# A change to a kernel

A Trainium2 kernel in Tile. Each change is traced through the code before it is run; then its result is given, and at the end why.

## The inputs

From the reference program:

~~~python
D_MODEL = 1024
BATCH = 1
SEQ = 256
DEPTH = 2
D_MIX = D_MODEL
D_RG = D_MIX // 2
RG_BLOCKS = 8
RG_BLOCK_W = D_RG // RG_BLOCKS
CONV_W = 4
RG_C = 8.0
GLA_HEADS = 4
GLA_VD = D_MIX - D_RG
GLA_KD = GLA_VD // 2
GLA_DK = GLA_KD // GLA_HEADS
GLA_DV = GLA_VD // GLA_HEADS
GLA_RANK = 16
GLA_TAU = 16.0
GLA_CHUNK = 64
D_IN = 2 * D_RG + 2 * GLA_KD + 2 * GLA_VD + GLA_RANK
D_FF = 2816
N_EXPERTS = 8
TOP_K = 2
N_DENSE = (DEPTH + 1) // 2
N_MOE = DEPTH // 2
EPS = 1e-6
CHUNK = 64
Q_BLOCK = 128
MLA_HEADS = 8
Q_LORA = 384
KV_LORA = 256
QK_NOPE = 64
QK_ROPE = 32
V_HEAD = 64
ROPE_THETA = 10000.0
MLSTM_HEADS = 8
MLSTM_HEAD_DIM = 64
MLSTM_W = MLSTM_HEADS * MLSTM_HEAD_DIM
MLSTM_CONV = 4
FFN_CONV = 3
MLA_W = MLA_HEADS * V_HEAD
IN_SIZES = (Q_LORA, KV_LORA, QK_ROPE,
            MLSTM_W, MLSTM_W, MLSTM_W, MLSTM_W,
            MLSTM_HEADS, MLSTM_HEADS,
            D_MODEL, D_MODEL)
IN_COLS = sum(IN_SIZES)
_drawn_inputs = setup_inputs
def setup_inputs(seed=0):
    out = dict(first_inputs(seed))
    for name, value in second_inputs(seed + 1).items():
        if name != "x":
            out[name + "_2"] = value
    return out
def setup_inputs(seed=0):
    import zlib
    import numpy as np
    out = dict(_drawn_inputs(seed))
    spreads = {}
    factors = {'rg_conv_b': 4.186,
     'rg_ba': 8.0,
     'rg_bx': 8.0,
     'gla_bg': 3.702,
     'gla_norm_g': 3.716,
     'norm_mix_w_2': 8.0,
     'q_norm_w_2': 8.0,
     'kv_norm_w_2': 8.0,
     'mlstm_conv_b_2': 64.0,
     'mlstm_head_norm_w_2': 8.0,
     'norm_ffn_w_2': 5.994,
     'ffn_conv_b_2': 6.382,
     'final_norm_w_2': 8.128}
    for name, (base, spread) in spreads.items():
        noise = np.random.default_rng([zlib.crc32(name.encode()), seed]).standard_normal(out[name].shape)
        drawn = base * np.exp(spread * noise) if base else spread * noise
        out[name] = __import__('jax').numpy.asarray(drawn.astype(out[name].dtype))
    for name, factor in factors.items():
        out[name] = (out[name] * factor).astype(out[name].dtype)
    return out
~~~

## The kernel

This version passes the check below. Parts that the changes do not touch are left out, as marked.

~~~python
# ... lines 1 to 4 stand in the diff
F32 = mybir.dt.float32
F32R = mybir.dt.float32r
I32 = mybir.dt.int32
U32 = mybir.dt.uint32
AF = mybir.ActivationFunctionType
ALU = mybir.AluOpType
AX = mybir.AxisListType
PSUM = bass.MemoryType.PSUM
P = 128
D = 1024
S = 256
KC = 8
EPS = 1e-6
DFF = 2816
NEXP = 8
# ... lines 20 to 26 stand in the diff
def constants():
    blocks, off = [], 0
    def put(name, a):
        nonlocal off
        full = np.zeros((P, a.shape[1]), np.float32)
        full[: a.shape[0]] = a
        CONST_COLS[name] = (off, a.shape[1])
        off += a.shape[1]
        blocks.append(full)
# ... lines 36 to 39 left out
    same = (i[:, None] // 64) == (i[None, :] // 64)
# ... lines 41 to 43 left out
    put("slots", np.tile(i[None, :] + 1, (P, 1)))
    put("experts", np.tile(np.arange(8)[None, :], (P, 1)))
# ... lines 46 to 58 left out
    first = (i % 32) < 16
    put("sgn_q", np.where(first, 1.0, -1.0)[:, None])
    put("sgn_k", np.where((i < 96) == first, -1.0, 1.0)[:, None])
    return np.concatenate(blocks, 1).astype(np.float32)
constants()
NCONST = sum(n for _, n in CONST_COLS.values())
class Kern:
    KP = 2
    def __init__(self, tc, A, out, ctx, dbg=None):
# ... lines 68 to 72 left out
        self.xp = pool("acts", bufs=1)
        self.ps = pool("psum", bufs=4, space=PSUM)
        self.uid = 0
        self.extra, self.turn, self.ahead = None, 0, []
    def nm(self, s):
        self.uid += 1
        return f"{s}_{self.uid}"
    def t(self, pool, shape, tag, dt=F32, bufs=None):
        kw = {} if bufs is None else {"bufs": bufs}
# ... lines 82 to 87 stand in the diff
    def tick(self):
        self.credit += self.rate
        while self.credit >= 1:
            self.credit -= 1
            if next(self.ada_it, "end") == "end":
                self.rate = self.credit = 0
    def stage(self, shape):
        n = NWS + (NEXTRA if self.extra else 0)
        self.turn = (self.turn + 1) % n
# ... lines 97 to 99 left out
    def halves(self, shape):
        return [self.t(self.wp, shape, n, F32R, NWH) for n in ("wh", "wl")]
    def wload(self, src, kc, n):
        if self.ahead:
            return self.ahead.pop(0)
        self.tick()
        f = self.stage((P, kc, n))
        h, l = self.halves((P, kc, n))
        self.nc.sync.dma_start(out=f, in_=src.rearrange("(k p) n -> p k n", p=P))
        self.nc.scalar.copy(h, f)
        self.nc.vector.tensor_tensor(l, f, h, ALU.subtract)
        return h, l
    def pieces(self, src, nk, c0, n):
        k = 0
        while k < nk:
            kc = min(self.KP * 512 // n, nk - k)
            h, l = self.wload(src[k * P:(k + kc) * P, c0:c0 + n], kc, n)
            for j in range(kc):
                yield k + j, h[:, j], l[:, j]
            k += kc
    def mm3(self, out, a, b, start, stop):
        mm = self.nc.tensor.matmul
        mm(out, lhsT=a[0], rhs=b[0], start=start, stop=False)
        mm(out, lhsT=a[0], rhs=b[1], start=False, stop=False)
        mm(out, lhsT=a[1], rhs=b[0], start=False, stop=stop)
    def wstat(self, src, c0, n, hT, nk=KC, tag="mm"):
        nt = n // P
        banks = [self.bank(tag, (P, 2, S)) for _ in range((nt + 1) // 2)]
        for k, wh, wl in self.pieces(src, nk, c0, n):
            for c in range(nt):
                cs = slice(c * P, (c + 1) * P)
                last = k == nk - 1 and (c % 2 == 1 or c == nt - 1)
                self.mm3(banks[c // 2][:, c % 2], (wh[:, cs], wl[:, cs]),
                         (hT[0][:, k, :], hT[1][:, k, :]), k == 0 and c % 2 == 0, last)
        return banks
    def xstat(self, src, c0, n, hT, nk=KC, tag="mm"):
        banks = [self.bank(tag) for _ in range(2)]
        for k, wh, wl in self.pieces(src, nk, c0, n):
            for t in range(2):
                ts = slice(t * P, (t + 1) * P)
                self.mm3(banks[t][:, :n], (hT[0][:, k, ts], hT[1][:, k, ts]), (wh, wl), k == 0, k == nk - 1)
        return banks
    def split(self, h, l, src):
        self.nc.scalar.copy(h, src)
        self.nc.vector.tensor_tensor(l, src, h, ALU.subtract)
    def split_scaled(self, h, l, src, w):
        self.nc.scalar.activation(h, src, AF.Copy, scale=w)
        self.nc.vector.scalar_tensor_tensor(l, src, w, h, op0=ALU.mult, op1=ALU.subtract)
    def transpose(self, out, in_):
        n = in_.shape[0]
        self.nc.tensor.transpose(out, in_, self.ident[:n, :n])
    def setup(self):
# ... lines 152 to 164 left out
        self.rp = self.ctx.enter_context(self.tc.tile_pool(name="rows", bufs=2))
        def columns(specs, tag, eng, pre=None):
            total = sum(n for _, _, n in specs)
            rows = self.t(self.rp, (P, P), "rows")
            r = 0
            for _, ap, n in specs:
                eng.dma_start(out=rows[r:r + n, :], in_=ap)
                r += n
            if pre is not None:
                pre()
            ps = self.bank("mm")
            self.transpose(ps[:, :total], rows[:total, :])
            cols = self.t(self.cp, (P, total), tag)
            nc.vector.tensor_copy(cols, ps[:, :total])
            r = 0
            for name, _, n in specs:
                self.col[name] = cols[:, r:r + n]
                r += n
# ... lines 183 to 189 left out
        self.XT = self.t(self.xp, (P, KC, S), "XT")
        def load_x():
# ... lines 192 to 196 left out
            columns([(("ada_b", 0), v(A["ada_b"][0]), 48), (("ada_b", 1), v(A["ada_b"][1]), 48),
                     (("norm_mix_g", 0), v(A["norm_mix_g"][0]), 8), (("norm_mix_g", 1), v(A["norm_mix_g"][1]), 8)],
                    "cols_b", nc.sync)
            for b in range(4):
                ps = self.bank("mm", (P, 2, S))
# ... lines 202 to 205 left out
                nc.scalar.copy(self.XT[:, 2 * b:2 * b + 2], ps)
        self.load_x = load_x
        def soon():
            specs = []
            for i in range(2):
# ... lines 211 to 213 left out
                specs.append((("rg_conv_w", i), v2(A["rg_conv_w"][i]), 16))
            columns(specs, "cols_1", nc.scalar)
# ... lines 216 to 220 left out
        self.rw = self.t(self.cp, (P, KC, NEXP), "rw")
        def later():
            nc.gpsimd.dma_start(out=self.rw, in_=A["router_w"][0].rearrange("(k p) e -> p k e", p=P))
            specs = []
            for i in range(2):
# ... lines 226 to 228 left out
                specs.append((("mlstm_conv_w_2", i), v2(A["mlstm_conv_w_2"][i]), 32))
            columns(specs, "cols_2", nc.gpsimd)
            columns([(("ada_b", 2), v(A["ada_b_2"][0]), 48), (("ada_b", 3), v(A["ada_b_2"][1]), 48),
                     ("final_g", v(A["final_g"]), 8), ("final_norm_w_2", v(A["final_norm_w_2"]), 8)], "cols_3", nc.gpsimd)
            for i in range(2):
                columns([(("ffn_conv_w_2", i, 0), v(A["ffn_conv_w_2"][i, 0]), 44),
                         (("ffn_conv_w_2", i, 1), v(A["ffn_conv_w_2"][i, 1]), 44)], f"cols_f{i}a", nc.gpsimd)
                columns([(("ffn_conv_w_2", i, 2), v(A["ffn_conv_w_2"][i, 2]), 44),
                         (("ffn_conv_b_2", i), v(A["ffn_conv_b_2"][i]), 44)], f"cols_f{i}b", nc.gpsimd)
        self.later = later
    def operand(self, shape=(P, 4, S)):
        return [self.t(self.xp, shape, "y4", F32R, 4) for _ in range(2)]
    def scr(self, shape, dt=F32):
        return self.t(self.xp, shape, "nrm", dt, 6)
    def softplus8(self, pool, lam):
        nc = self.nc
        n = lam.shape[1]
        tmp = [self.t(pool, (P, n), f"sp{j}") for j in range(6)]
        z, w, w2, acc, m, r = tmp
        nc.scalar.activation(z, lam, AF.Abs)
        nc.scalar.activation(z, z, AF.Exp, scale=-1.0)
# ... lines 250 to 252 left out
        nc.vector.tensor_tensor(w2, w, w, ALU.mult)
        nc.vector.memset(acc, 1.0 / 17)
        for d in (15, 13, 11, 9, 7, 5, 3, 1):
            nc.vector.tensor_tensor(acc, acc, w2, ALU.mult)
# ... lines 257 to 259 left out
        nc.vector.tensor_scalar(acc, acc, 2.0, None, op0=ALU.mult)
        nc.vector.tensor_tensor(acc, acc, m, ALU.add)
        res = self.t(self.cp, (P, n), self.nm("sp8"))
        nc.vector.tensor_scalar(res, acc, 8.0, None, op0=ALU.mult)
        return res
    def ada_unit(self, i, grp):
# ... lines 266 to 268 left out
        acc = self.t(self.xp, (P, D), "ada", bufs=2)
        for k in range(KC):
            f = self.stage((P, D))
            nc.sync.dma_start(out=f, in_=w[k * P:(k + 1) * P, grp * D:(grp + 1) * D])
            cc = c[:, k:k + 1]
            if k == 0:
                nc.vector.tensor_scalar(acc, f, cc, None, op0=ALU.mult)
            else:
# ... lines 277 to 284 stand in the diff
        nc = self.nc
        i, grp, acc = self.ada_open
        self.ada_open = None
        li = i % 2
        ps = self.bank("mm")
        for k in range(KC):
            nc.tensor.matmul(ps[:, k:k + 1], lhsT=acc[:, k * P:(k + 1) * P], rhs=self.one_col,
                             start=(k == 0), stop=(k == KC - 1))
        m = self.modcol(i, grp)
        nc.vector.tensor_tensor(m, ps[:, :KC], self.col["ada_b", i][:, grp * 8:grp * 8 + 8], ALU.add)
        if grp in (1, 4):
            g = self.col[(("norm_mix_g", "norm_ffn_g") if i < 2 else ("norm_mix_w_2", "norm_ffn_w_2"))[grp // 4], li]
            nc.vector.scalar_tensor_tensor(m, m, 1.0, g, op0=ALU.add, op1=ALU.mult)
    def ada_all(self, start=0):
        self.mod = [self.t(self.cp, (P, 48), f"modt{i}") for i in range(4)]
# ... lines 300 to 306 stand in the diff
    def need(self, i, *grps):
        while not {(i, g) for g in grps} <= self.ada_done:
            next(self.ada_it, None)
        if self.ada_open is not None and self.ada_open[:2] in {(i, g) for g in grps}:
            self.ada_finish()
    def rstd(self, ss, n, count, tag="rstd"):
        nc = self.nc
        v = self.t(self.xp, (P, n), tag + "v", bufs=4)
        nc.vector.tensor_scalar(v, ss, 1.0 / count, EPS, op0=ALU.mult, op1=ALU.add)
        r = self.t(self.xp, (P, n), tag, bufs=4)
        nc.gpsimd.tensor_tensor(r, v, self.nhalf[:, :n], ALU.pow)
        return r
    def token_rms(self):
        nc = self.nc
        ps = self.bank("mm")
        for k in range(KC):
            sq = self.t(self.xp, (P, S), "sq", bufs=3)
            nc.scalar.activation(sq, self.XT[:, k], AF.Square)
            for t in range(2):
                nc.tensor.matmul(ps[:, t:t + 1], lhsT=sq[:, t * P:(t + 1) * P], rhs=self.one_col,
                                 start=(k == 0 and t == 0), stop=(k == KC - 1 and t == 1))
        return self.rstd(ps[:, 0:2], 2, D, tag="rstd2")
# ... lines 329 to 332 left out
    def bcast(self, r):
        nc = self.nc
        ps = self.bank("mm")
# ... lines 336 to 339 left out
    def double_norm(self, g, gsc):
        nc = self.nc
        w = self.t(self.cp, (P, KC, 2), "onesg")
        nc.vector.memset(w[:, :, 0], 1.0)
        nc.vector.tensor_tensor(w[:, :, 1], g, g, ALU.mult)
        gg = self.t(self.cp, (P, KC), "gscg")
        nc.vector.tensor_tensor(gg, g, gsc, ALU.mult)
        ps = self.bank("mm", (P, 2, 2))
        for k in range(KC):
            sq = self.t(self.xp, (P, S), "sq", bufs=3)
            nc.scalar.activation(sq, self.XT[:, k], AF.Square)
            for t in range(2):
                nc.tensor.matmul(ps[:, :, t], lhsT=sq[:, t * P:(t + 1) * P], rhs=w[:, k],
                                 start=(k == 0 and t == 0), stop=(k == KC - 1 and t == 1))
        v1, v2 = self.t(self.xp, (P, 2), "ss1", bufs=1), self.t(self.xp, (P, 2), "ss2", bufs=1)
        nc.vector.tensor_scalar(v1, ps[:, 0], 1.0 / D, EPS, op0=ALU.mult, op1=ALU.add)
        nc.vector.scalar_tensor_tensor(v2, v1, EPS * D, ps[:, 1], op0=ALU.mult, op1=ALU.add)
        r1, r2 = [self.t(self.xp, (P, 2), "rstd2", bufs=4) for _ in range(2)]
        nc.vector.tensor_scalar(v2, v2, 1.0 / D, None, op0=ALU.mult)
# ... lines 359 to 361 left out
        def apply():
            for k in range(KC):
                nc.vector.scalar_tensor_tensor(self.XT[:, k], self.XT[:, k], g[:, k:k + 1], rb1, op0=ALU.mult, op1=ALU.mult)
        return gg, rb2, apply
    def norm_mod(self, sh, gsc, rb=None):
        nc = self.nc
        rb = self.token_rstd() if rb is None else rb
        h = self.t(self.xp, (P, KC, S), "hTh", F32R)
        l = self.t(self.xp, (P, KC, S), "hTl", F32R)
        for q in range(2):
            f = self.scr((P, 4, S))
            for j in range(4):
                k = q * 4 + j
                nc.vector.scalar_tensor_tensor(f[:, j], self.XT[:, k], gsc[:, k:k + 1], rb, op0=ALU.mult, op1=ALU.mult)
                nc.scalar.activation(h[:, k], f[:, j], AF.Identity, bias=sh[:, k:k + 1])
                nc.vector.scalar_tensor_tensor(l[:, k], f[:, j], sh[:, k:k + 1], h[:, k], op0=ALU.add, op1=ALU.subtract)
        return h, l
    def residual(self, acc, gate):
        for k in range(KC):
            self.nc.vector.scalar_tensor_tensor(self.XT[:, k], acc[k // 2][:, k % 2], gate[:, k:k + 1], self.XT[:, k],
                                                op0=ALU.mult, op1=ALU.add)
    def final_norm(self, g, dst=None):
        nc = self.nc
        rb = self.token_rstd()
        for k in range(KC):
# ... lines 387 to 401 left out
    def down(self, acc, src, r0, nk, aT, first, last):
        for k in range(0, nk, self.KP):
            kc = min(self.KP, nk - k)
            for n in range(2):
                wh, wl = self.wload(src[r0 + k * P:r0 + (k + kc) * P, n * 512:(n + 1) * 512], kc, 512)
                for c in range(4):
                    cs = slice(c * P, (c + 1) * P)
# ... lines 409 to 412 left out
    def hybrid(self, i, hT, mp):
        nc, A, col = self.nc, self.A, self.col
        w_in = A["w_in"][i]
        T = lambda shape, tag, dt=F32, bufs=None: self.t(mp, shape, tag, dt, bufs)
# ... lines 417 to 432 left out
        ps = self.bank("acc")
# ... lines 434 to 437 left out
        ps = self.bank("acc", (P, 2, S))
# ... lines 439 to 445 left out
        nc.scalar.activation(ax, ax, AF.Exp, scale=-1.0)
        nc.scalar.activation(ax, ax, AF.Ln, bias=self.one_col)
# ... lines 448 to 455 left out
        nc.scalar.activation(e1, d1, AF.Exp, scale=1.0 / 16)
        nc.scalar.activation(e2, d1, AF.Exp, scale=-1.0 / 16)
        nc.scalar.activation(e3, B, AF.Exp, scale=1.0 / 16)
        nc.scalar.activation(d2, d2, AF.Exp, scale=1.0 / 16)
# ... lines 460 to 485 left out
        ps = self.bank("acc", (P, 4, P))
# ... lines 487 to 491 left out
        st = {}
# ... lines 493 to 561 left out
        nc.scalar.activation(a_, r_, AF.Exp, scale=-1.0)
# ... lines 563 to 578 left out
    def swiglu(self, hT, fp):
        nc, A = self.nc, self.A
        w1, w3, w2 = A["ffn_w1"][0], A["ffn_w3"][0], A["ffn_w2"][0]
        groups = [(g * 512, min(512, DFF - g * 512)) for g in range((DFF + 511) // 512)]
        acc = None
        pend = None
        for c0, n in groups + [(None, 0)]:
            cur = None
            if c0 is not None:
                h1 = self.wstat(w1, c0, n, hT)
# ... lines 589 to 593 left out
                h3 = self.wstat(w3, c0, n, hT)
                aH, aL = self.operand((P, n // P, S))
# ... lines 596 to 598 left out
                cur = (c0, n, aH, aL)
            if acc is None:
                acc = self.acc_banks()
            if pend is not None:
                p0, pn, pH, pL = pend
                self.down(acc, w2, p0, pn // P, (pH, pL), p0 == 0, p0 + pn == DFF)
            pend = cur
        return acc
    def router_prep(self, sh, gsc):
        nc, rw = self.nc, self.rw
        rwg, rc = self.t(self.cp, (P, KC, NEXP), "rwg"), self.t(self.cp, (P, NEXP), "rc")
        nc.vector.tensor_tensor(rwg, rw, gsc[:, :, None].to_broadcast([P, KC, NEXP]), ALU.mult)
        ps = self.bank("mm")
        for k in range(KC):
            nc.tensor.matmul(ps[:, :NEXP], lhsT=sh[:, k:k + 1].to_broadcast([P, P]), rhs=rw[:, k],
                             start=(k == 0), stop=(k == KC - 1))
        nc.vector.tensor_copy(rc, ps[:, :NEXP])
        return rwg, rc
    def moe(self, sh, gsc, router, pools, mid):
        nc, A = self.nc, self.A
        w1, w3, w2 = A["moe_w1"][0], A["moe_w3"][0], A["moe_w2"][0]
        gate = self.modcol(1, 5)
        mo, ep, experts = pools
        T = lambda shape, tag, dt=F32, bufs=None: self.t(mo, shape, tag, dt, bufs)
        ss = T((P, 2, 2), "ss")
        rows = {}
        for q in range(2):
            for t in range(2):
                ps = rows[t, q] = self.bank("mm")
                for j in range(4):
                    self.transpose(ps[:, j * P:(j + 1) * P], self.XT[:, q * 4 + j, t * P:(t + 1) * P])
                sq = self.t(self.xp, (P, 512), "tmp", bufs=1)
                nc.scalar.activation(sq, ps, AF.Square, accum_out=ss[:, t, q:q + 1])
        rwg, rc = router
        ps = self.bank("acc", (P, 2, NEXP))
        for k in range(KC):
            for t in range(2):
                nc.tensor.matmul(ps[:, t], lhsT=self.XT[:, k, t * P:(t + 1) * P], rhs=rwg[:, k],
                                 start=(t == 0 and k == 0), stop=(t == 1 and k == KC - 1))
        total = T((P, 2), "total")
        nc.vector.tensor_tensor(total, ss[:, :, 0], ss[:, :, 1], ALU.add)
        r = self.rstd(total, 2, D, tag="rstd2")
        lg = T((P, 2, NEXP), "lg")
# ... lines 642 to 649 left out
        sel, gates, oh = T((P, 2, NEXP), "sel"), T((P, 2, NEXP), "gates"), T((P, 2, NEXP), "oh")
        ids = self.c["experts"][:, None, :].to_broadcast([P, 2, NEXP])
        nc.vector.tensor_tensor(sel, ids, mf[:, :, 0:1].to_broadcast([P, 2, NEXP]), ALU.is_equal)
        nc.vector.tensor_tensor(oh, ids, mf[:, :, 1:2].to_broadcast([P, 2, NEXP]), ALU.is_equal)
        both = T((P, 2, NEXP), "both")
        nc.vector.tensor_tensor(both, sel, oh, ALU.add)
        ps = self.bank("acc", (P, 2, NEXP))
# ... lines 657 to 659 left out
        pos = T((P, 2, NEXP), "pos")
        placed = nc.vector.scalar_tensor_tensor(pos, ps, 1.0, both, op0=ALU.add, op1=ALU.mult).ins
        htH, htL = (self.t(self.xp, (P, 2, D), n, F32R) for n in ("hTh", "hTl"))
        for (t, q), ps in rows.items():
            cs = slice(q * 512, (q + 1) * 512)
            self.split(htH[:, t, cs], htL[:, t, cs], ps)
        with self.tc.issue_after(placed):
# ... lines 667 to 671 left out
            nc.vector.tensor_tensor(ex, ex, rs, ALU.mult)
            for t in range(2):
                nc.vector.tensor_scalar(gates[:, t], sel[:, t], rs[:, t:t + 1], None, op0=ALU.mult)
                nc.vector.scalar_tensor_tensor(gates[:, t], oh[:, t], ex[:, t:t + 1], gates[:, t], op0=ALU.mult, op1=ALU.add)
        ps = self.bank("acc")
        for t in range(2):
            nc.tensor.matmul(ps[:, :NEXP], lhsT=self.ones, rhs=both[:, t], start=(t == 0), stop=(t == 1))
        cnt, cnti = T((P, 1), "cnt"), T((P, 1), "cnti", I32)
# ... lines 680 to 813 stand in the diff
                    nc.sync.dma_start(out=w[:, :, :n], in_=src.rearrange("(k p) n -> p k n", p=P))
                    return w
                for c0, n in groups:
                    out = []
                    for w in (w1, w3):
                        ps = self.bank("mm")
                        for k in range(0, KC, 2):
                            wt = load(w[e][k * P:(k + 2) * P, c0:c0 + n], n)
                            for j in range(2):
                                nc.tensor.matmul(ps[:, :n], lhsT=x[:, k + j], rhs=wt[:, j, :n],
                                                 start=(k + j == 0), stop=(k + j == KC - 1))
                        out.append(ps)
                    s = self.t(fp, (P, 512), "fs")
                    nc.scalar.activation(s[:, :n], out[0][:, :n], AF.Silu)
                    nc.vector.tensor_tensor(s[:, :n], out[1][:, :n], s[:, :n], ALU.mult)
                    ps = self.bank("mm", (P, 4, P))
                    nk = n // P
                    for j in range(nk):
                        self.transpose(ps[:, j], s[:, j * P:(j + 1) * P])
                    a = self.t(fp, (P, 4, P), "fa")
                    nc.vector.tensor_copy(a[:, :nk], ps[:, :nk])
                    for k in range(0, nk, 2):
                        for h in range(2):
                            wt = load(w2[e][c0 + k * P:c0 + (k + 2) * P, h * 512:(h + 1) * 512], 512)
# ... lines 838 to 853 stand in the diff
        nc.vector.tensor_scalar(ang, pf, C["inv"], None, op0=ALU.mult)
        magic = 12582912.0
        res = []
        for phase in (0.0, 0.25):
            n, r = (b1[:, 2], b2[:, 0]) if phase else (b2[:, 1], b2[:, 2])
            nc.vector.tensor_scalar(n, ang, 1.0 / TWO_PI, phase, op0=ALU.mult, op1=ALU.add)
            nc.vector.tensor_scalar(n, n, magic, None, op0=ALU.add)
            nc.vector.tensor_scalar(n, n, -magic, None, op0=ALU.add)
# ... lines 862 to 872 left out
            res.append(r)
        sn, cs = res
        nc.vector.tensor_copy(self.rot["c"], cs)
        nc.vector.tensor_scalar(self.rot["s"], sn, C["sgn_k"], None, op0=ALU.mult)
        nc.vector.tensor_copy(self.rot["q"][64:96], cs[64:96])
        nc.vector.tensor_scalar(self.rot["q"][96:128], sn[96:128], C["sgn_q"][96:128], None, op0=ALU.mult)
    def chan_norm(self, F, n, count, w, H, L):
        nc = self.nc
        sq = self.scr((P, n, S))
        nc.scalar.activation(sq, F, AF.Square)
        ps = self.bank("acc")
# ... lines 884 to 890 left out
        self.split(H, L, F)
    def mixer2(self, i, hT, mp):
        nc, A, col = self.nc, self.A, self.col
        w_in = A["w_in_2"][i]
        T = lambda shape, tag, dt=F32, bufs=None: self.t(mp, shape, tag, dt, bufs)
        E8 = lambda dt=F32: T((P, 8, S), "e8", dt, 4)
        E4 = lambda shape, dt=F32: self.t(self.xp, shape, "nrm", dt, 6)
        gb = T((40, 1), "gb")
        gw = self.stage((P, KC, 40))
# ... lines 900 to 904 left out
        gh, gl = self.halves((P, KC, 40))
        self.split(gh, gl, gw)
        pgate = self.bank("acc")
        for k in range(KC):
            self.mm3(pgate[:40, :S], (gh[:, k], gl[:, k]), (hT[0][:, k], hT[1][:, k]), k == 0, k == KC - 1)
        b1 = self.wstat(w_in, 0, 512, hT)
        Fq, Fk = E4((P, 3, S)), E4((P, 2, S))
        (qH, qL), (vH, vL) = self.operand((P, 3, S)), self.operand((P, 2, S))
        nc.scalar.copy(Fq[:, 0:2], b1[0])
        nc.vector.tensor_copy(Fq[:, 2], b1[1][:, 0])
        nc.vector.tensor_copy(Fk[:, 0], b1[1][:, 1])
        b2 = self.wstat(w_in, 512, 256, hT)
        kr = E4((32, S))
        nc.scalar.copy(Fk[:, 1], b2[0][:, 0])
        nc.vector.tensor_copy(kr, b2[0][:32, 1])
# ... lines 920 to 924 left out
        def conv(g):
            bs = self.wstat(w_in, 672 + g * 512, 512, hT)
            for b in range(2):
                for j in range(2):
                    c = g * 4 + b * 2 + j
                    nc.scalar.activation(mqk[:, c], bs[b][:, j], AF.Identity, bias=cb[:, c:c + 1], scale=cw[:, 24 + c:25 + c])
                for j in range(2):
                    c = g * 4 + b * 2 + j
                    x, u = bs[b][:, j], mqk[:, c]
# ... lines 934 to 940 left out
        G, R = E4((8, 4, S)), E4((8, 4, S))
        ig, lf, Bc, Mx = G[:, 0], G[:, 1], G[:, 2], G[:, 3]
        tmp, mn = R[:, 0], R[:, 1]
# ... lines 944 to 946 left out
        nc.scalar.activation(tmp, tmp, AF.Exp, scale=-1.0)
        nc.scalar.activation(tmp, tmp, AF.Ln, bias=self.one_col[:8])
# ... lines 949 to 955 left out
        for n in range(4):
            cs = slice(n * 64, (n + 1) * 64)
# ... lines 958 to 960 left out
        wi, fl, ws, nM = R[:, 0], R[:, 1], R[:, 2], R[:, 3]
# ... lines 962 to 967 left out
        ps = self.bank("acc", (P, 2, 4, 8))
# ... lines 969 to 974 left out
        ps = self.bank("acc", (P, 4, 4))
# ... lines 976 to 1001 left out
        for g in range(2):
            wh, wl = self.wload(A["w_ukv_2"][i][:, g * 512:(g + 1) * 512], 2, 512)
            for b in range(2):
                ps = self.bank("acc", (P, 2, S))
                for hh in range(2):
                    cs = slice((b * 2 + hh) * P, (b * 2 + hh + 1) * P)
# ... lines 1008 to 1020 left out
        ps = self.bank("acc", (P, 2, S))
# ... lines 1022 to 1096 left out
        st = [T((P, 4, 65), f"st{n}") for n in range(3)]
# ... lines 1098 to 1111 left out
        for t in range(2):
# ... lines 1113 to 1132 left out
            for q in range(2):
                pi = self.bank("acc", (P, 4, 65))
                r = slice(q * 64, q * 64 + 64)
                for n in (2 * t, 2 * t + 1):
                    half = slice((n % 2) * 64, (n % 2) * 64 + 64)
# ... lines 1138 to 1165 left out
            for c in range(4):
                self.split_scaled(ylH[:, c, ts], ylL[:, c, ts], ps[:, c], hw[:, c:c + 1])
        gm = E8()
        for g in range(2):
            bs = self.wstat(w_in, 2736 + g * 512, 512, hT)
            for b in range(2):
                nc.scalar.activation(gm[:, g * 4 + b * 2:g * 4 + b * 2 + 2], bs[b], AF.Sigmoid)
        for g in range(2):
            bs = self.wstat(A["w_br_mla_2"][i], g * 512, 512, (ymH, ymL), nk=4)
            for b in range(2):
                c = slice(g * 4 + b * 2, g * 4 + b * 2 + 2)
                nc.vector.tensor_tensor(gm[:, c], bs[b], gm[:, c], ALU.mult)
        mgs = []
        for g in range(2):
# ... lines 1180 to 1183 left out
            mgs.append(mg)
        mH, mL = E8(F32R), E8(F32R)
        for g in range(2):
            mg = mgs[g]
            bs = self.wstat(A["w_br_mlstm_2"][i], g * 512, 512, (ylH, ylL), nk=4)
            for b in range(2):
                c = slice(g * 4 + b * 2, g * 4 + b * 2 + 2)
                nc.vector.tensor_tensor(mg[:, b * 2:b * 2 + 2], bs[b], mg[:, b * 2:b * 2 + 2], ALU.mult)
                nc.vector.tensor_tensor(gm[:, c], gm[:, c], mg[:, b * 2:b * 2 + 2], ALU.add)
                self.split(mH[:, c], mL[:, c], gm[:, c])
        acc = self.acc_banks()
        self.down(acc, A["w_out_2"][i], 0, 8, (mH, mL), True, True)
        return acc
    def conv_ffn(self, i, hT, fp):
        nc, A, col = self.nc, self.A, self.col
        wu, wd = A["ffn_w_up_2"][i], A["ffn_w_down_2"][i]
        groups = [(g * 512, min(512, DFF - g * 512)) for g in range((DFF + 511) // 512)]
        taps = [col["ffn_conv_w_2", i, j] for j in range(3)]
        cb = col["ffn_conv_b_2", i]
        acc, pend = None, None
        def conv(c0, n, tile):
            banks = self.wstat(wu, c0, n, hT)
            for b in range((n // P + 1) // 2):
                cs = range(2 * b, min(2 * b + 2, n // P))
                for c in cs:
                    k = c0 // P + c
                    nc.scalar.activation(tile[:, c], banks[b][:, c % 2], AF.Identity, bias=cb[:, k:k + 1],
                                         scale=taps[2][:, k:k + 1])
                for c in cs:
                    k = c0 // P + c
# ... lines 1214 to 1218 left out
        for c0, n in groups + [(None, 0)]:
            cur = None
            if c0 is not None:
                ua = self.t(fp, (P, n // P, S), "ua", bufs=2)
                uv = self.t(fp, (P, n // P, S), "uv", bufs=2)
                conv(c0, n, ua)
                nc.scalar.activation(ua, ua, AF.Gelu_apprx_tanh)
                conv(DFF + c0, n, uv)
                aH, aL = self.operand((P, n // P, S))
                nc.vector.tensor_tensor(ua, ua, uv, ALU.mult)
                self.split(aH, aL, ua)
                cur = (c0, n, aH, aL)
            if acc is None:
                acc = self.acc_banks()
            if pend is not None:
                p0, pn, pH, pL = pend
                self.down(acc, wd, p0, pn // P, (pH, pL), p0 == 0, p0 + pn == DFF)
            pend = cur
        return acc
    def run(self, stop=None, block2_only=False):
        A = self.A
        self.setup()
        self.ada_done = set()
        self.ada_open = None
        self.rate = self.credit = 0
        self.ada_it = self.ada_all(2 if block2_only else 0)
        self.load_x()
        rb = self.token_rstd()
        if block2_only:
            self.soon()
            self.later()
        moe, experts = ExitStack(), ExitStack()
        for i in range(0 if not block2_only else 2, 2):
            self.need(i, 0, 1)
            hT = self.norm_mod(self.modcol(i, 0), self.modcol(i, 1), rb=rb if i == 0 else None)
# ... lines 1254 to 1256 left out
            with self.tc.tile_pool(name=f"mix{i}", bufs=1) as mp:
                rg, gl = self.hybrid(i, hT, mp)
            if i == 1:
                mo = moe.enter_context(self.tc.tile_pool(name="moe", bufs=1))
                ep = experts.enter_context(self.tc.tile_pool(name="experts", bufs=2))
# ... lines 1262 to 1265 left out
            if i == 1:
                self.extra, self.turn, self.rate = ep, TURN, 0
                ahead = [self.wload(A[w][0][0][k * P:(k + 2) * P, :512], 2, 512) for w, k in PRE]
# ... lines 1269 to 1275 left out
                self.later()
            self.need(i, 3, 4)
            if i == 0:
                self.rate = RATES[1]
                hT = self.norm_mod(self.modcol(i, 3), self.modcol(i, 4))
                with self.tc.tile_pool(name=f"ffn{i}", bufs=1) as fp:
                    acc = self.swiglu(hT, fp)
                    self.need(i, 5)
                    self.residual(acc, self.modcol(i, 5))
            else:
                self.need(i, 5)
                self.need(2, 0, 1)
                self.rate = 0
                self.moe(self.modcol(i, 3), self.modcol(i, 4), router, (mo, ep, experts), mid=self.rotary)
                moe.close()
            if stop == f"xf{i}":
                return
        if stop == "x1":
            self.final_norm(self.col["final_g"])
            return
        for i in range(2, 4):
            self.need(i, 0, 1)
            if i == 2 and not block2_only:
# ... lines 1299 to 1306 left out
            with self.tc.tile_pool(name=f"mix{i}", bufs=1) as mp:
# ... lines 1308 to 1315 left out
            with self.tc.tile_pool(name=f"ffn{i}", bufs=1) as fp:
                acc = self.conv_ffn(i - 2, hT, fp)
# ... lines 1318 to 1322 left out
def build(tc, A, out, dbg=None, stop=None):
    with ExitStack() as ctx:
# ... lines 1325 to 1327 left out
def kernel(**inputs):
    import concourse.bacc as bacc
    import concourse.tile as tile
    from concourse.bass_utils import run_bass_kernel_spmd
# ... lines 1332 to 1337 left out
    out = nc.dram_tensor("out_0_dram", (1, S, D), F32, kind="ExternalOutput").ap()
# ... lines 1339 to 1342 left out
~~~

## The check

Each version is built for the chip and then run in the instruction-level simulator with its race detector on. The run must end, and the outputs must be finite and agree with the reference within bounds. A version can fail by a data race, a semaphore race, a deadlock, NaN or inf, wrong values, a read of memory that it has not written, or a refusal by the build. The simulator fills memory that was never written with NaN and refuses most reads of bytes that still belong to an earlier tile. Tile gives a tile its slot at its first write; tiles of one tag take their slots in the order in which the code first writes them, while other ready work may be reordered; a deadlock over slots is found when the kernel is built.

## Change 1, to the kernel above

~~~diff
--- before.py
+++ after.py
@@ -1,4 +1,4 @@
-from contextlib import ExitStack, nullcontext
+from contextlib import ExitStack, contextmanager
 import numpy as np
 import concourse.bass as bass
 from concourse import mybir
@@ -20,7 +20,8 @@
 TWO_PI = 6.283185307179586
 CONST_COLS = {}
 TURN = 13
-COLL = 2560
+LA = 5
+ORD = [mybir.EngineType.Activation, mybir.EngineType.DVE, mybir.EngineType.PE]
 PRE = [('moe_w1',0),('moe_w1',2),('moe_w1',4),('moe_w1',6),('moe_w3',0),('moe_w3',2)]
 NWS, NEXTRA, NWH = 5, 9, 6
 RATES = [0.85, 0.9, 0.6, 0.5, 0.35, 0.4, 0.2]
@@ -82,6 +83,19 @@
         return pool.tile(list(shape), dt, tag=tag, name=self.nm(tag), **kw)
     def bank(self, tag="mm", shape=(P, 512)):
         return self.ps.tile(list(shape), F32, tag=tag, name=self.nm(tag))
+    @contextmanager
+    def ordered(self, *engines):
+        traced = self.nc.cur_bb.bb.instructions
+        last = traced[-1]
+        yield
+        start = next(k for k in reversed(range(len(traced))) if traced[k] is last) + 1
+        before = {}
+        for ins in traced[start:]:
+            if ins.engine in engines:
+                if ins.engine in before:
+                    self.tc.add_manual_dep(ins, before[ins.engine], mybir.DependencyInfo(
+                        mybir.DependencyClass.NoSync, mybir.DependencyReason.DATA))
+                before[ins.engine] = ins.name
     def save(self, name, tile_ap):
         if name in self.dbg:
             self.nc.sync.dma_start(out=self.dbg[name], in_=tile_ap)
@@ -277,8 +291,10 @@
                 nc.vector.scalar_tensor_tensor(acc, f, cc, acc, op0=ALU.mult, op1=ALU.add)
             if k == 3:
                 self.ada_finish()
+            if k == KC - 1:
+                self.ada_open = (i, grp, acc)
+                self.ada_done.add((i, grp))
             yield
-        self.ada_open = (i, grp, acc)
     def ada_finish(self):
         if self.ada_open is None:
             return
@@ -300,7 +316,6 @@
         for i in range(start, 4):
             for grp in (1, 0, 2, 4, 3, 5):
                 yield from self.ada_unit(i, grp)
-                self.ada_done.add((i, grp))
         self.ada_finish()
     def modcol(self, i, grp):
         return self.mod[i][:, grp * 8:grp * 8 + 8]
@@ -680,134 +695,185 @@
         nc.vector.tensor_reduce(cnt, ps[:, :NEXP], AX.X, ALU.max)
         nc.vector.tensor_copy(cnti, cnt)
         def select(pool, e, base):
-            mr = self.t(pool, (P, 2, P), "pmr", F32R, bufs=2)
+            mr, m = self.t(pool, (P, 2, P), "pmr", F32R, bufs=2), self.t(pool, (P, 2, P), "pm", bufs=2)
             for t in range(2):
                 nc.vector.tensor_scalar(mr[:, t], self.c["slots"], float(base), pos[:, t, e:e + 1],
                                         op0=ALU.add, op1=ALU.is_equal)
-            m = self.t(pool, (P, 2, P), "pm", bufs=2)
             nc.vector.tensor_copy(m, mr)
+            return mr, m
+        def dispatch(pool, e, m, dt):
             ps = self.bank("mm")
             for t in range(2):
-                nc.tensor.matmul(ps[:, 0:1], lhsT=m[:, t], rhs=r[:, t:t + 1], start=(t == 0), stop=False)
-                nc.tensor.matmul(ps[:, 1:2], lhsT=m[:, t], rhs=gates[:, t, e:e + 1], start=False, stop=(t == 1))
+                nc.tensor.matmul(ps[:, S:S + 1], lhsT=m[:, t], rhs=r[:, t:t + 1], start=(t == 0), stop=False)
+                nc.tensor.matmul(ps[:, S + 1:S + 2], lhsT=m[:, t], rhs=gates[:, t, e:e + 1], start=False, stop=False)
             sg = self.t(pool, (P, 2), "sgate", bufs=2)
-            nc.vector.tensor_copy(sg, ps[:, 0:2])
-            return mr, m, sg
-        def gather(mr, sr, sink):
-            for q in range(2):
-                ps = self.bank("mm")
-                for t in range(2):
-                    for z, part in enumerate((htH, htL)):
-                        nc.tensor.matmul(ps, lhsT=mr[:, t], rhs=part[:, t, q * 512:(q + 1) * 512],
-                                         start=(t == 0 and z == 0), stop=(t == 1 and z == 1))
-                g = self.scr((P, 512))
-                nc.scalar.activation(g, ps, AF.Copy, scale=sr)
-                ps = self.bank("mm", (P, 4, P))
-                for j in range(4):
-                    self.transpose(ps[:, j], g[:, j * P:(j + 1) * P])
-                sink(q, ps)
-        def scatter(pool, m, dt):
-            ps = self.bank("mm", (P, 2, P))
             for t in range(2):
-                self.transpose(ps[:, t], m[:, t])
+                self.transpose(ps[:, t * P:(t + 1) * P], m[:, t])
+            nc.vector.tensor_copy(sg, ps[:, S:S + 2])
             mT = self.t(pool, (P, 2, P), "pmT", dt, bufs=2)
-            nc.vector.tensor_copy(mT, ps)
-            return mT.rearrange("p a b -> p (a b)")
-        def combine(mT, parts, h):
-            for b in (2 * h, 2 * h + 1):
-                ps = self.bank("mm", (P, 2, S))
-                for j in range(2):
-                    cs = slice((b % 2 * 2 + j) * P, (b % 2 * 2 + j + 1) * P)
-                    for z, part in enumerate(parts):
-                        nc.tensor.matmul(ps[:, j], lhsT=part[:, cs], rhs=mT, start=(j == 0 and z == 0),
-                                         stop=(j == 1 and z == len(parts) - 1))
-                for j in range(2):
-                    k = b * 2 + j
-                    nc.vector.scalar_tensor_tensor(self.XT[:, k], ps[:, j], gate[:, k:k + 1], self.XT[:, k],
-                                                   op0=ALU.mult, op1=ALU.add)
+            nc.vector.tensor_copy(mT.rearrange("p a b -> p (a b)"), ps[:, :S])
+            return mT.rearrange("p a b -> p (a b)"), sg
+        def gather(q, mr, sg):
+            ps = self.bank("acc")
+            for t in range(2):
+                for z, part in enumerate((htH, htL)):
+                    nc.tensor.matmul(ps, lhsT=mr[:, t], rhs=part[:, t, q * 512:(q + 1) * 512],
+                                     start=(t == 0 and z == 0), stop=(t == 1 and z == 1))
+            g = self.t(self.xp, (P, 512), "tmp", bufs=1)
+            nc.scalar.activation(g, ps, AF.Copy, scale=sg[:, 0:1])
+            return g
+        def turned(q, g, x):
+            ps = self.bank("acc", (P, 4, P))
+            for j in range(4):
+                self.transpose(ps[:, j], g[:, j * P:(j + 1) * P])
+            for j in range(4):
+                k = q * 4 + j
+                nc.scalar.activation(x[:, j], ps[:, j], AF.Identity, bias=sh[:, k:k + 1], scale=gsc[:, k:k + 1])
+        def combine(mT, parts, b):
+            ps = self.bank("mm", (P, 2, S))
+            for j in range(2):
+                k = b * 2 + j
+                for z, part in enumerate(parts):
+                    nc.tensor.matmul(ps[:, j], lhsT=part[:, k * P:(k + 1) * P], rhs=mT, start=(j == 0 and z == 0),
+                                     stop=(j == 1 and z == len(parts) - 1))
+            for j in range(2):
+                k = b * 2 + j
+                nc.vector.scalar_tensor_tensor(self.XT[:, k], ps[:, j], gate[:, k:k + 1], self.XT[:, k],
+                                               op0=ALU.mult, op1=ALU.add)
         groups = [(g * 512, min(512, DFF - g * 512)) for g in range((DFF + 511) // 512)]
-        cur, pend = {}, None
-        def collect(e):
-            mr, m, sg = select(ep, e, 0)
-            xH, xL = self.operand((P, KC, P))
-            def sink(q, ps):
-                x = self.scr((P, 4, P))
-                for j in range(4):
-                    k = q * 4 + j
-                    nc.scalar.activation(x[:, j], ps[:, j], AF.Identity, bias=sh[:, k:k + 1], scale=gsc[:, k:k + 1])
-                self.split(xH[:, q * 4:q * 4 + 4], xL[:, q * 4:q * 4 + 4], x)
-            gather(mr, sg[:, 0:1], sink)
-            cur[e] = dict(x=(xH, xL), mT=scatter(ep, m, F32R), sg=sg[:, 1:2])
-        def first(w, e, c0, n):
-            xH, xL = cur[e]["x"]
-            ps = self.bank("mm")
-            for k, wh, wl in self.pieces(w[e], KC, c0, n):
-                self.mm3(ps[:, :n], (xH[:, k], xL[:, k]), (wh, wl), k == 0, k == KC - 1)
-            return ps
-        def columns(e, c0, n, s):
+        steps = []
+        ex_ = [dict() for _ in range(NEXP + 1)]
+        def work(fn, *args):
+            steps.append((lambda: fn(*args),))
+        def first(w, e, g, key):
+            c0, n = groups[g]
+            kc = self.KP * 512 // n
+            def use(k, wh, wl):
+                E = ex_[e]
+                if k == 0:
+                    E[key, g] = self.bank("mm")
+                xH, xL = E["x"]
+                for j in range(kc):
+                    self.mm3(E[key, g][:, :n], (xH[:, k + j], xL[:, k + j]), (wh[:, j], wl[:, j]),
+                             k + j == 0, k + j == KC - 1)
+            return [(lambda wh, wl, k=k: use(k, wh, wl), w[e][k * P:(k + kc) * P, c0:c0 + n], kc, n)
+                    for k in range(0, KC, kc)]
+        def gated(e, g):
+            n = groups[g][1]
+            E = ex_[e]
+            s = E["s", g] = self.scr((P, 512))
+            nc.scalar.activation(s[:, :n], E.pop(("h1", g))[:, :n], AF.Silu)
+        def product(e, g):
+            n = groups[g][1]
+            s = ex_[e]["s", g]
+            nc.vector.tensor_tensor(s[:, :n], ex_[e].pop(("h3", g))[:, :n], s[:, :n], ALU.mult)
+        def columns(e, g):
+            s = ex_[e].pop(("s", g))
             ps = self.bank("mm", (P, 4, P))
-            nk = n // P
+            nk = groups[g][1] // P
             for j in range(nk):
                 self.transpose(ps[:, j], s[:, j * P:(j + 1) * P])
             aH, aL = self.scr((P, 4, P), F32R), self.scr((P, 4, P), F32R)
             self.split(aH[:, :nk], aL[:, :nk], ps[:, :nk])
-            return aH, aL
-        def second(e, c0, n, aH, aL):
+            ex_[e]["a", g] = aH, aL
+        def second(e, g):
+            c0, n = groups[g]
             nk = n // P
-            if c0 == 0:
-                cur[e]["acc"] = [self.bank("acc") for _ in range(2)]
-            acc = cur[e]["acc"]
-            for k in range(0, nk, self.KP):
-                for h in range(2):
-                    wh, wl = self.wload(w2[e][c0 + k * P:c0 + (k + self.KP) * P, h * 512:(h + 1) * 512], self.KP, 512)
-                    for j in range(self.KP):
-                        self.mm3(acc[h], (aH[:, k + j], aL[:, k + j]), (wh[:, j], wl[:, j]),
-                                 c0 == 0 and k + j == 0, c0 + n == DFF and k + j == nk - 1)
-            out = []
-            for h in range(2) if c0 + n == DFF else ():
-                oH, oL = self.scr((P, 512), F32R), self.scr((P, 512), F32R)
-                self.split_scaled(oH, oL, acc[h], cur[e]["sg"])
-                out.append((cur[e]["mT"], (oH, oL), h))
-            return out
-        def finish(out):
-            for o in out:
-                combine(*o)
-            out.clear()
-        rows_out = []
-        collect(0)
+            def use(k, h, wh, wl):
+                E = ex_[e]
+                if "acc" not in E:
+                    E["acc"] = [self.bank("acc") for _ in range(2)]
+                aH, aL = E["a", g]
+                for j in range(self.KP):
+                    self.mm3(E["acc"][h], (aH[:, k + j], aL[:, k + j]), (wh[:, j], wl[:, j]),
+                             c0 == 0 and k + j == 0, c0 + n == DFF and k + j == nk - 1)
+            return [(lambda wh, wl, k=k, h=h: use(k, h, wh, wl),
+                     w2[e][c0 + k * P:c0 + (k + self.KP) * P, h * 512:(h + 1) * 512], self.KP, 512)
+                    for k in range(0, nk, self.KP) for h in range(2)]
+        def result(e):
+            E = ex_[e]
+            oH, oL = self.scr((P, D), F32R), self.scr((P, D), F32R)
+            for h, acc in enumerate(E.pop("acc")):
+                hs = slice(h * 512, (h + 1) * 512)
+                self.split_scaled(oH[:, hs], oL[:, hs], acc, E["sg"][:, 1:2])
+            E["o"] = oH, oL
+        def add(e, *bs):
+            for b in bs:
+                combine(ex_[e]["mT"], ex_[e]["o"], b)
+        def collect(e, step):
+            E = ex_[e]
+            if step == 0:
+                E["m"] = select(ep, e, 0)
+            elif step == 1:
+                E["mT"], E["sg"] = dispatch(ep, e, E["m"][1], F32R)
+                E["g"] = gather(0, E["m"][0], E["sg"])
+                E["x"] = self.operand((P, KC, P))
+            else:
+                q = step - 2
+                x = self.t(self.xp, (P, 4, P), "ada", bufs=2)
+                turned(q, E["g"], x)
+                if q == 0:
+                    E["g"] = gather(1, E["m"][0], E["sg"])
+                self.split(E["x"][0][:, q * 4:q * 4 + 4], E["x"][1][:, q * 4:q * 4 + 4], x)
+        prev = None
         for e in range(NEXP):
-            if e == 4:
-                mid()
-            for c0, n in groups:
-                with self.tc.issue_after(placed) if e == 0 and c0 == 0 else nullcontext():
-                    h1 = first(w1, e, c0, n)
-                    s = self.scr((P, 512))
-                    nc.scalar.activation(s[:, :n], h1[:, :n], AF.Silu)
-                if pend is not None:
-                    part = columns(*pend)
-                finish(rows_out)
-                h3 = first(w3, e, c0, n)
-                nc.vector.tensor_tensor(s[:, :n], h3[:, :n], s[:, :n], ALU.mult)
-                if c0 == COLL and e + 1 < NEXP:
-                    collect(e + 1)
-                if pend is not None:
-                    rows_out = second(*pend[:3], *part)
-                pend = (e, c0, n, s)
-        finish(rows_out)
-        finish(second(*pend[:3], *columns(*pend)))
+            more = e + 1 < NEXP
+            for g in range(len(groups)):
+                ps1, ps3 = first(w1, e, g, "h1"), first(w3, e, g, "h3")
+                half = len(ps1) // 2
+                if g == 1 and more:
+                    work(collect, e + 1, 1)
+                if g == 2 and e:
+                    work(add, e - 1, 2, 3)
+                steps += ps1[:half]
+                if prev:
+                    work(columns, *prev)
+                steps += ps1[half:]
+                work(gated, e, g)
+                if g == 1 and more:
+                    work(collect, e + 1, 2)
+                steps += ps3
+                work(product, e, g)
+                if g == 1 and more:
+                    work(collect, e + 1, 3)
+                if g == 0 and more:
+                    work(collect, e + 1, 0)
+                if g == 1 and e:
+                    work(add, e - 1, 0, 1)
+                if prev:
+                    steps += second(*prev)
+                if g == 0 and e:
+                    work(result, e - 1)
+                prev = (e, g)
+        work(columns, *prev)
+        steps += second(*prev)
+        work(result, NEXP - 1)
+        work(add, NEXP - 1, 0, 1, 2, 3)
+        for step in range(4):
+            collect(0, step)
+        loads = [st[1:] for st in steps if len(st) > 1]
+        ready, at = [], 0
+        with self.ordered(*(nc_e for nc_e in ORD)):
+            for st in steps:
+                if len(st) == 1:
+                    st[0]()
+                    continue
+                while len(ready) < min(at + LA + 1, len(loads)):
+                    ready.append(self.wload(*loads[len(ready)]))
+                st[0](*ready[at])
+                ready[at] = None
+                at += 1
+        mid()
         self.extra = None
         experts.close()
         count = nc.values_load(cnti[0:1, 0:1], min_val=0, max_val=S)
         with self.tc.tile_pool(name="spill", bufs=2) as fp, self.tc.If(count > P):
             for e in range(NEXP):
-                mr, m, sg = select(fp, e, P)
+                mr, m = select(fp, e, P)
+                mT, sg = dispatch(fp, e, m, F32)
                 x = self.t(fp, (P, KC, P), "fx")
-                def sink(q, ps):
-                    for j in range(4):
-                        k = q * 4 + j
-                        nc.scalar.activation(x[:, k], ps[:, j], AF.Identity, bias=sh[:, k:k + 1], scale=gsc[:, k:k + 1])
-                gather(mr, sg[:, 0:1], sink)
-                mT = scatter(fp, m, F32)
+                for q in range(2):
+                    turned(q, gather(q, mr, sg), x[:, q * 4:q * 4 + 4])
                 acc = [self.bank("acc") for _ in range(2)]
                 def load(src, n):
                     w = self.t(fp, (P, 2, 512), "fw")
@@ -838,16 +904,17 @@
                             for j in range(2):
                                 nc.tensor.matmul(acc[h], lhsT=a[:, k + j], rhs=wt[:, j], start=(c0 == 0 and k + j == 0),
                                                  stop=(c0 + n == DFF and k + j == nk - 1))
+                rows = self.scr((P, D))
                 for h in range(2):
-                    o = self.t(fp, (P, 512), "fs")
-                    nc.scalar.activation(o, acc[h], AF.Copy, scale=sg[:, 1:2])
-                    combine(mT, (o,), h)
+                    nc.scalar.activation(rows[:, h * 512:(h + 1) * 512], acc[h], AF.Copy, scale=sg[:, 1:2])
+                for b in range(4):
+                    combine(mT, (rows,), b)
     def rotary(self):
         nc = self.nc
         C = self.c
         self.rot = {n: self.t(self.cp, (P, S), "rot_" + n) for n in ("q", "c", "s")}
-        pi_ = self.scr((P, S), I32)
-        b1, b2 = self.scr((P, 3, S)), self.scr((P, 3, S))
+        pi_ = self.t(self.xp, (P, S), "tmp", I32, 1)
+        b1, b2 = (self.t(self.xp, (P, 3, S), "ada", bufs=2) for _ in range(2))
         pf, ang = b1[:, 0], b1[:, 1]
         nc.gpsimd.dma_start(out=pi_, in_=self.A["positions_2"].to_broadcast([P, S]))
         nc.vector.tensor_copy(pf, pi_)
~~~

### Trace

1. The diff in order.
 - Imports: `contextmanager` replaces `nullcontext`.
 - `LA = 5` and `ORD` (Activation, DVE, PE) replace `COLL`.
 - `ordered()` adds a NoSync edge from each instruction to the previous traced one on the same engine.
 - `ada_unit`/`ada_all`: `ada_open` and `ada_done` are set at k = 7, before the yield.
 - `select` returns `mr, m`. `dispatch` computes r, gates and the transposes of m in one "mm" bank, and writes `sgate` and `pmT` (bufs=2 each).
 - `gather` and `turned` use "acc" banks, "tmp" (bufs=1) and "ada" (bufs=2). `combine` does one b per call.
 - The expert loop becomes a list `steps`, with loads issued up to LA ahead (tags `wh`/`wl`, 6 slots).
 - The spill path reuses these helpers. `mid()` moves after the loop, and `rotary` uses "tmp" and "ada".

2. Do the preloaded weights match? `PRE` is w1 k = 0,2,4,6, then w3 k = 0,2. The first six entries of `loads` for e=0, g=0 are `ps1` k = 0,2,4,6, then `ps3` k = 0,2. They agree, and with `prev` None nothing comes between them.

3. Does lookahead overrun the halves? For use `at`, `ready` grows to at+6 entries, so loads at..at+5 are live, which is 6. `NWH` is 6, and load at+5 takes the slot of at-1, whose use is already traced. This closes. Group n=256 has kc=4, size 4*256 = 1024 elements, the same as 2*512.

4. PSUM in `dispatch`: columns S and S+1 (256, 257) take the accumulating matmuls, and columns 0..255 take the transposes. The first matmul has start=True and clears the bank's bits. By the Trainium skill's PSUM page a 4-byte transpose sets bits only on its own columns. If it carries `first_mm` it clears bits but not data, and the sums are already complete by then. `stop=False` has no hardware effect there. Values close.

5. Tag "nrm", 6 slots of 4 KiB. At (e, 2) when `columns` runs, o has 2, s has 1 and the new a pair has 2, giving 5. The old a pair was last read by the traced `second`. `result` at g=0 adds o after `second`; with s that makes 3, plus at most the dying a pair. This fits.

6. Tag "acc", 4 banks. Two are held from `second(e,0)`, traced in (e,1), until `result(e)` in (e+1,0). `gather` and `turned` each need one briefly, so the count stays at 4 or below. Tag "mm": h1 dies at `gated`, h3 at `product`, and the others are transient. This closes.

7. Tag "y4", 4 slots. x(e) is live until `first` of w3 at g=5. x(e+1) starts at (e,1), when x(e-1) is finished. Two pairs make 4, which fits. "tmp": `turned(0)` reads g before `gather(1)` is traced. This closes too.

8. Tag "sgate", bufs=2. sg(0) is written before the loop and sg(1) in (0,1). sg(2) is written in (1,1), and sg(0)'s last read is `result(0)`, traced at the end of (1,0). Fine.

9. Tag "pmT", bufs=2, same exercise. `collect(0, 1)` before the ordered block writes mT(0). In (0,1) `work(collect, e + 1, 1)` writes mT(1). In (1,1) the same line calls `collect(2, 1)`, so `dispatch` writes mT(2) with `nc.vector.tensor_copy(mT.rearrange(...), ps[:, :S])`. That third tile needs the slot of mT(0) or mT(1). Is mT(0) finished?
 - Its readers are `combine(ex_[e]["mT"], ...)` in `add(0, ...)`.
 - `if g == 1 and e: work(add, e - 1, 0, 1)` is appended in (1,1), after `ps3`, while `collect(2,1)` is appended ahead of `ps1`.
 - `if g == 2 and e: work(add, e - 1, 2, 3)` is appended at the top of (1,2).
 - So all four reads of mT(0) are traced after the write of mT(2). mT(1) is read later still, in e=2.

10. Can the scheduler run those reads first? The block is inside `self.ordered(...)` over Activation, DVE and PE. `ordered` gives every DVE instruction an edge to its predecessor, and likewise on PE. The mT(2) copy is on DVE, so each later DVE instruction waits behind it. The matmuls of `add(0,2,3)` on PE stand behind every PE instruction of (1,1). Among those are the matmuls of `second(1,0)`, traced at the end of (1,1), which read `aL`. `aL` comes from `split` in `columns(1,0)`, a DVE subtract traced after the mT(2) copy. That subtract cannot issue until mT(2) is written.

11. The cycle is: mT(2) copy needs mT(0)'s slot; the release needs the matmuls of `add(0,2,3)`; these need `second(1,0)` on PE; that needs the DVE subtract of `columns(1,0)`; that is ordered behind the mT(2) copy. Does e=0 escape? At (0,1) only mT(0) and mT(1) exist, so the first trip is clean. A middle trip such as e=4 would hold mT(3), mT(4) and mT(5) in the same way, and e=7 has no collect. The first failure is in e=1.

12. Does `ordered` really see these instructions? It walks `traced[start:]` after the yield and filters on `ins.engine`. `nc.vector`, `nc.tensor` and `nc.scalar` instructions carry those engines, so the edges exist. Only the sync and GpSimd queues are left free, and neither reads mT.

13. `rotary` holds b1 and b2 in both "ada" slots. A partly accumulated ada unit would collide there. The ada position depends on omitted hybrid lines, so this stays open and does not carry the verdict.

14. Weighing: values, PSUM bits and load pairing hold. The three-deep life of `pmT` against two slots, with engine order pinned, closes a cycle on every schedule. It should be met while slots are assigned at build time, before any simulation. The forecast is a deadlock.

Verdict before the run: it deadlocks (chance of passing: 5 in 100).

### Result

The version deadlocked.

~~~text
DeadlockException: Deadlock detected!
Tile pmT_1161_6401 (needed by I-6402, InstTensorCopy from kernel.py::714) is waiting for a slot of tag 'pmT' of pool 'experts' (bufs=2); all of that tag's slots are held by pmT_869_5288, pmT_908_5439.
Tile wx_1230_6665 (needed by I-6668, InstDMACopy from kernel.py::122) is waiting for a slot of tag 'wx' of pool 'experts' (bufs=9); all of that tag's slots are held by wx_1166_6412, wx_1170_6425, wx_1176_6446, wx_1179_6458, wx_1187_6491, wx_1212_6593, wx_1215_6605, wx_1220_6631, wx_1224_6644.
Tile ws_1247_6728 (needed by I-6731, InstDMACopy from kernel.py::122) is waiting for a slot of tag 'ws' of pool 'wts' (bufs=5); all of that tag's slots are held by ws_1191_6504, ws_1194_6516, ws_1197_6528, ws_1204_6567, ws_1209_6581.
If the tiles on a line above must be live at the same time, raise bufs= for their tag or give some of them another tag.
  line 1406, in kernel: with tile.TileContext(nc) as tc:
~~~

## Trying a fix

Steps 9 to 11 found it: pmT_1161 is mT(2), held out by mT(0) and mT(1); the wx and ws waits queue behind. The collect must follow `add(e - 1, 2, 3)`. Moving its last three steps to group 3 needs no SBUF, unlike a third pmT slot.

~~~diff
--- before.py
+++ after.py
@@ -822,5 +822,5 @@
                 ps1, ps3 = first(w1, e, g, "h1"), first(w3, e, g, "h3")
                 half = len(ps1) // 2
-                if g == 1 and more:
+                if g == 3 and more:
                     work(collect, e + 1, 1)
                 if g == 2 and e:
@@ -831,9 +831,9 @@
                 steps += ps1[half:]
                 work(gated, e, g)
-                if g == 1 and more:
+                if g == 3 and more:
                     work(collect, e + 1, 2)
                 steps += ps3
                 work(product, e, g)
-                if g == 1 and more:
+                if g == 3 and more:
                     work(collect, e + 1, 3)
                 if g == 0 and more:
~~~

All reads of mT(e-1) now precede the write of mT(e+1) in traced order, so two pmT slots suffice. At group 3 the expert holds two "acc" banks, leaving two for the short-lived banks of `gather` and `turned`. x(e+1) is still ready before expert e+1. What remains is a fault hidden behind the deadlock: a half-finished ada unit would leave `rotary` only one "ada" slot. A pass is more likely than not. Chance of passing: 77 in 100.

The patched version stopped with an error in the simulator.

~~~text
RuntimeError: I-5285: start=True matmul into mm_867_5279 clears the has_written bits of its PSUM bank on partitions 0-127 while an accumulation group is still open there (no stop=True yet): that group's next start=False matmul would overwrite its partial sums instead of accumulating
~~~

### A second try, on top of the first

The first cause was right: the build now gets through and the run reaches the simulator, where a fault that the deadlock hid shows. The message names mm_867, numbered just before pmT_869 of the first message, so it is the bank of `dispatch` for expert 0. There the sums for columns S and S+1 end with `start=False, stop=False`, so no matmul closes their group; the first `self.transpose` into the same bank then starts and clears its bits. Step 4 passed this over with "`stop=False` has no hardware effect there". A repair can close the sums before any later start. Tracing the closed transposes first and ending the sums with `stop=(t == 1)` does so and keeps the old two-column pattern. The spill's `dispatch` is mended with it; `combine` and `gather` already close their groups.

~~~diff
--- before.py
+++ after.py
@@ -705,9 +705,9 @@
             ps = self.bank("mm")
             for t in range(2):
-                nc.tensor.matmul(ps[:, S:S + 1], lhsT=m[:, t], rhs=r[:, t:t + 1], start=(t == 0), stop=False)
-                nc.tensor.matmul(ps[:, S + 1:S + 2], lhsT=m[:, t], rhs=gates[:, t, e:e + 1], start=False, stop=False)
+                self.transpose(ps[:, t * P:(t + 1) * P], m[:, t])
             sg = self.t(pool, (P, 2), "sgate", bufs=2)
             for t in range(2):
-                self.transpose(ps[:, t * P:(t + 1) * P], m[:, t])
+                nc.tensor.matmul(ps[:, S:S + 1], lhsT=m[:, t], rhs=r[:, t:t + 1], start=(t == 0), stop=False)
+                nc.tensor.matmul(ps[:, S + 1:S + 2], lhsT=m[:, t], rhs=gates[:, t, e:e + 1], start=False, stop=(t == 1))
             nc.vector.tensor_copy(sg, ps[:, S:S + 2])
             mT = self.t(pool, (P, 2, P), "pmT", dt, bufs=2)
~~~

The transposes are closed one by one, and the sums then start on a bank with no open group. That start clears bits, not data, so the transposed columns stay readable, as the Trainium skill's PSUM page states. The last sum closes the group. Slots and PSUM counts are unchanged, so the build should still hold. A later fault in values or a race, not reached by this run, is the remaining risk; a pass is likely. Chance of passing: 86 in 100.

The patched version passed the check.

The run confirms that the build finds slots for every tile and that the simulated outputs pass; it was not run on a chip. The first patch cures the deadlock; it gives up two groups of lead for the last three steps of `collect`. The second patch only quiets the check: a start clears bits and not data, so the sums and the transposed columns hold the same values in either order. Trying `stop=(t == 1)` without the reorder remains open. In the first try, "must follow `add(e - 1, 2, 3)`" holds only for the step of `collect` that writes `pmT`, with two `pmT` slots, the engines pinned and reads in `add(e - 1, 2, 3)` that wait for that write.

## Why change 1 failed

The deadlock rule comes from the check's text and the message: a tile waits at its first write until a slot of its tag is released. Before the change, `collect(e + 1)` ran at `COLL`, the last group, after `finish` had combined expert e-1, so two mT sufficed.

The second rule is the simulator's: in this kernel a matmul with start=True may not clear the bits of a bank on partitions where a group is open that no stop=True has closed. Before the change `scatter` had its own bank and the sums ended with `stop=(t == 1)`. By the Trainium skill's PSUM page such a start clears bits, not data, and `last_mm` has no observable effect. No sum followed the transposes in `dispatch`, so the stored sums were not at risk there.

On a chip. The build stops while the instructions are being ordered, so no program exists and nothing reaches a chip.

On a chip. The build stops while the instructions are being ordered, so no program exists and nothing reaches a chip.

The trace in hindsight. Steps 9 to 11 decided the deadlock. Step 5 is false in "At (e,2) when `columns` runs, o has 2": `add(e - 1, 2, 3)` is traced before `columns` there, so o is already finished. The count of 5 belongs to `columns` at (e,1): o 2, the previous s 1, the new a pair 2, still below 6. Step 13 rested on omitted lines, and so did the remaining fault that the first try named; the patched version keeps b1 and b2 in "ada" and passes, so no deadlock came of them. Step 4 is right about the stored values but missed the open group, to which the simulator objects; step 14's "PSUM bits" did not hold for the check. The shared bank itself passes in the patched version.

To carry over. When a change software-pipelines work across iterations, compare for each tag the first write of a tile with the last reads of the older tiles that fill the tag's `bufs` slots: at least one of those tiles must be finished without waiting, through data, slots or pinned engine order, for the new write. When it merges two uses of a PSUM bank, check that each group is closed before the next start=True on the same partitions of that bank.
